# A change to a kernel

A Trainium2 kernel in Tile. Each change is traced through the code before it is run; then its result is given, and at the end why.

## The inputs

From the reference program:

~~~python
D_MODEL = 2048
BATCH = 1
SEQ = 256
DEPTH = 1
D_A = D_MODEL // 2
D_B = D_MODEL // 2
D_C = D_MODEL // 2
GROUP = 128
N_GROUPS_B = D_B // GROUP
CHUNK = 128
CONV_A = 3
CONV_C = 31
N_BRANCH = 3
D_FF = -(-8 * D_MODEL // (3 * 256)) * 256
LN_EPS = 1e-5
DEEPNORM_ALPHA = (2 * DEPTH) ** 0.25
DEEPNORM_BETA = (8 * DEPTH) ** -0.25
D_IN = 3 * D_A + 2 * D_B + 2 * D_C + N_BRANCH * D_MODEL
SPLITS = (D_A, 2 * D_A, 3 * D_A, 3 * D_A + D_B, 3 * D_A + 2 * D_B,
          3 * D_A + 2 * D_B + D_C, 3 * D_A + 2 * D_B + 2 * D_C)
kernel_name = "hybrid_gated_conv_sgu_conformer_deepnorm"
_first_inputs = setup_inputs
_narrow_inputs = setup_inputs
~~~

The reference program's inputs, by name, type and shape:

~~~text
x: float32 [1, 256, 2048]
ln_in_g: float32 [2048]
ln_in_b: float32 [2048]
w_in: float32 [1, 2048, 13312]
gate_bias: float32 [1, 6144]
conv_a_w: float32 [1, 3, 1024]
sg_ln_g: float32 [1, 1024]
sg_ln_b: float32 [1, 1024]
sg_w: float32 [1, 8, 128, 128]
sg_b: float32 [1, 8, 128]
cc_conv_w: float32 [1, 31, 1024]
cc_conv_b: float32 [1, 1024]
cc_ln_g: float32 [1, 1024]
cc_ln_b: float32 [1, 1024]
w_branch: float32 [1, 3, 1024, 2048]
w_out: float32 [1, 2048, 2048]
ln_mix_g: float32 [1, 2048]
ln_mix_b: float32 [1, 2048]
w_ffn_in: float32 [1, 2048, 11264]
w_ffn_out: float32 [1, 5632, 2048]
ln_ffn_g: float32 [1, 2048]
ln_ffn_b: float32 [1, 2048]
~~~

## The kernel

This version passes the check below. Parts that the changes do not touch are left out, as marked.

~~~python
from contextlib import ExitStack
import concourse.bass as bass
import concourse.tile as tile
from concourse import bass_utils, mybir
from concourse.masks import make_identity
from concourse._compat import with_exitstack
F32 = mybir.dt.float32
F32R = mybir.dt.float32r
BF16 = mybir.dt.bfloat16
AF = mybir.ActivationFunctionType
ALU = mybir.AluOpType
P = 128
D = 2048
S = 256
NT = S // P
DA = D // 2
KC = 31
KA = 3
DFF = 5632
EPS = 1e-5
ALPHA = 2.0 ** 0.25
NW = 512
KT = 2
RAW_BUFS = 4
SPLIT_BUFS = 7
DMA_AHEAD = 5
SPLIT_AHEAD = 3
DEFER = 2
BACKGROUND = 2
WARM = 16
SKEW = 5
POOL_SPLIT = (0,)
ACT_BLOCKS = (3, 2)
SKEW_IN = 4
SKEW_OUT = 6
# ... lines 36 to 41 stand in the diff
OFF_BU, OFF_BV = 3 * DA, 4 * DA
OFF_CA, OFF_CG = 5 * DA, 6 * DA
OFF_G = 7 * DA
@with_exitstack
def trunk_kernel(ctx: ExitStack, tc: tile.TileContext, x, ln_in_g, ln_in_b, w_in, gate_bias,
                 conv_a_w, sg_ln_g, sg_ln_b, sg_w, sg_b, cc_conv_w, cc_conv_b, cc_ln_g, cc_ln_b,
                 w_branch, w_out, ln_mix_g, ln_mix_b, w_ffn_in, w_ffn_out, ln_ffn_g, ln_ffn_b, out):
    nc = tc.nc
    PSUM = bass.MemoryType.PSUM
    const = ctx.enter_context(tc.tile_pool(name="const", bufs=1))
    wp = ctx.enter_context(tc.tile_pool(name="wp", bufs=SPLIT_BUFS))
    act = ctx.enter_context(tc.tile_pool(name="act", bufs=1))
    tmp = ctx.enter_context(tc.tile_pool(name="tmp", bufs=8))
    small = ctx.enter_context(tc.tile_pool(name="small", bufs=4))
    halves = [ctx.enter_context(tc.tile_pool(name=f"ps_half{i}", bufs=4, space=PSUM)) for i in range(2)]
    def acc_bank():
        return halves[0].tile([P, NW], F32, name="acc")
    def tp_bank():
        return blocks(halves[1].tile([P, NW], F32, name="acc"))
    x2d = x.rearrange("b s d -> (b s) d")
    out2d = out.rearrange("b s d -> (b s) d")
    def cols(j, w=NW):
        return slice(j * w, (j + 1) * w)
    def new_tmp():
        return tmp.tile([P, NW], F32, name="tmp")
    def blocks(ap):
        return ap.rearrange("p (b d) -> p b d", d=P)
    plan = []
    chunk = {}
    def add_chunk(key, src, n0, kt0, nk):
        chunk[key] = (len(plan), nk)
        for k in range(0, nk, KT):
            r0 = (kt0 + k) * P
            plan.append(src[r0:r0 + KT * P, n0:n0 + NW].rearrange("(k p) n -> p k n", p=P))
    block = {}
    fast = set()
    def add_block(key, src, n0, kt0, nk, pairs=0):
        rest = nk - 2 * pairs
        lead = min(LEAD, rest)
        steps, k = [("one", 2 * pairs + q) for q in range(lead)], 2 * pairs + lead
        for i in range(pairs):
            steps.append(("pair", i))
            upto = 2 * pairs + lead + (rest - lead) * (i + 1) // pairs
            steps.extend(("one", q) for q in range(k, upto))
            k = upto
        steps.extend(("one", q) for q in range(k, nk))
        block[key] = []
        for kind, q in steps:
            ks = (q,) if kind == "one" else (2 * q, 2 * q + 1)
            block[key].append((kind, q, len(plan)))
            if kind == "pair":
                fast.add(len(plan))
            for kk in ks:
                r0 = (kt0 + kk) * P
                plan.append(src[r0:r0 + P, n0:n0 + 2 * NW].rearrange("p (n c) -> p n c", c=NW))
    raw_t, split_t = {}, {}
    state = {"dma": 0, "split": 0}
    background = []
    def split_tile(t, n=KT):
        hi = wp.tile([P, KT, NW], F32R, name="whi")[:, 0:n, :]
        nc.scalar.copy(out=hi, in_=t)
        lo = wp.tile([P, KT, NW], F32R, name="wlo")[:, 0:n, :]
        nc.vector.tensor_tensor(out=lo, in0=t, in1=hi.bitcast(F32), op=ALU.subtract)
# ... lines 105 to 111 stand in the diff
        if ADDER:
            nc.gpsimd.dma_start(out=b12, in_=b22, accum_op=ALU.add)
        else:
            add(b12, b12, b22)
        add(ts[:, 1, :], ts[:, 0, :], b22)
        second = split_tile(t1)
        if ADDER:
            nc.scalar.copy(out=ts[:, 2, :], in_=ts[:, 1, :])
            nc.gpsimd.dma_start(out=ts[:, 2, :], in_=b21, accum_op=ALU.add)
        else:
            add(ts[:, 2, :], ts[:, 1, :], b21)
        low = split_tile(ts[:, 0:2, :])
        first = split_tile(t0)
        last = split_tile(ts[:, 2:3, :], 1)
# ... lines 126 to 137 left out
            hi = wp.tile([P, KT, NW], F32R, name="whi")
# ... lines 139 to 147 left out
        t = wp.tile([P, KT, NW], F32, name="wraw", bufs=RAW_BUFS)
# ... lines 149 to 154 left out
    def pump(i):
# ... lines 156 to 158 left out
            load_one()
        while state["split"] < min(len(plan), i + 1 + SPLIT_AHEAD) and may_split():
            split_one()
        for _ in range(min(BACKGROUND, len(background))):
            background.pop(0)()
    def mm_tile(ps, xh, xl, t, k, hi, lo, kk, first, last):
        ts = cols(t, P)
        nc.tensor.matmul(ps, lhsT=xh[:, k, ts], rhs=hi[:, kk, :], start=first, stop=False)
        nc.tensor.matmul(ps, lhsT=xh[:, k, ts], rhs=lo[:, kk, :], start=False, stop=False)
        nc.tensor.matmul(ps, lhsT=xl[:, k, ts], rhs=hi[:, kk, :], start=False, stop=last)
    deferred = []
    clock = [0]
    def defer(fn, after=DEFER):
        deferred.append((clock[0] + after, fn))
    def run_deferred():
        due = [f for at, f in deferred if at <= clock[0]]
        deferred[:] = [d for d in deferred if d[0] > clock[0]]
        for f in due:
            f()
    def gemm(key, xs, evac, skew=0):
        first_tile, nk = chunk[key]
        xh, xl = xs
        ps = [acc_bank() for _ in range(NT)]
        n = nk // KT
        for i in range(n + skew):
            if i < n:
                pump(first_tile + i)
            for t, ii in ((0, i), (1, i - skew)):
                if not 0 <= ii < n:
                    continue
                hi, lo = split_t[first_tile + ii]
                for kk in range(KT):
                    k = ii * KT + kk
                    mm_tile(ps[t], xh, xl, t, k, hi, lo, kk, k == 0, k == nk - 1)
                if ii == n - 1:
                    if t == NT - 1:
                        halves.reverse()
                    evac(t, ps[t])
            clock[0] += 1
            run_deferred()
        for i in range(n):
            split_t.pop(first_tile + i)
    def product(ps, a, b, first, last):
        (ah, al), (bh, bl) = a, b
        nc.tensor.matmul(ps, lhsT=ah, rhs=bh, start=first, stop=False)
        nc.tensor.matmul(ps, lhsT=ah, rhs=bl, start=False, stop=False)
        nc.tensor.matmul(ps, lhsT=al, rhs=bh, start=False, stop=last)
    def gemm_block(key, xs, evac, combos=None):
        steps = block[key]
        xh, xl = xs
        pairs = sum(kind == "pair" for kind, _, _ in steps)
        outs = {at: acc_bank() for at in ((0, 1), (1, 1), (0, 0), (1, 0))}
        adds, shared = {}, None
        def a_of(k, t):
            return xh[:, k, cols(t, P)], xl[:, k, cols(t, P)]
        def c_of(i, c):
            return combos[0][:, c, i, :], combos[1][:, c, i, :]
        for s_, (kind, q, tile_) in enumerate(steps):
            pump(tile_)
            b = split_t.pop(tile_)
            first, last = s_ == 0, s_ == len(steps) - 1
            if kind == "one":
                hi, lo = b
                for i, ((t, n), ps) in enumerate(outs.items()):
                    product(ps, a_of(q, t), (hi[:, n, :], lo[:, n, :]), first, last)
                    if last:
                        evac(i, t, n, ps, adds.get((t, n)))
            else:
                if q == 0:
                    shared = [halves[1].tile([P, NW], F32, name="acc") for _ in range(4)]
                p1, p5, p6, p7 = shared
                st, sp = q == 0, q == pairs - 1
                product(outs[0, 1], a_of(2 * q + 1, 0), b["b21"], first, last)
                product(outs[0, 0], c_of(q, 3), b["b22"], first, last)
                product(p5, c_of(q, 0), b["t1"], st, sp)
                product(p6, c_of(q, 1), b["t2"], st, sp)
                product(p1, a_of(2 * q, 0), b["b11"], st, sp)
                product(p7, c_of(q, 2), b["t3"], st, sp)
                product(outs[1, 1], a_of(2 * q + 1, 1), b["t4"], first, last)
                if sp:
                    c1, u, r, v, w = (new_tmp() for _ in range(5))
                    nc.scalar.copy(out=c1, in_=p1)
                    nc.vector.tensor_tensor(out=u, in0=p6, in1=c1, op=ALU.add)
                    nc.vector.tensor_tensor(out=r, in0=p5, in1=u, op=ALU.subtract)
                    nc.vector.tensor_tensor(out=v, in0=u, in1=p7, op=ALU.subtract)
                    nc.vector.tensor_tensor(out=w, in0=p7, in1=r, op=ALU.add)
                    adds = {(0, 1): c1, (1, 1): v, (0, 0): r, (1, 0): w}
            clock[0] += 1 if kind == "one" else 2
            run_deferred()
        halves.reverse()
    def transpose4(src):
        tp = tp_bank()
        for b in range(4):
            nc.tensor.transpose(out=tp[:, b, :], in_=src[:, b, :], identity=ident)
        return tp
    def split_to(dst, b0, t, src):
        h = dst[0][:, b0:b0 + 4, cols(t, P)]
        nc.scalar.copy(out=h, in_=src)
        nc.vector.tensor_tensor(out=dst[1][:, b0:b0 + 4, cols(t, P)], in0=src, in1=h.bitcast(F32),
                                op=ALU.subtract)
    def mean_rstd(stats, mv=None, rs=None):
        if mv is None:
            mv = small.tile([P, 2], F32, name="mv")
        nc.vector.bn_aggr(out=mv, in_=stats)
        r = small.tile([P, 1], F32, name="ve")
        nc.gpsimd.tensor_scalar(out=r, in0=mv[:, 1:2], scalar1=EPS, scalar2=None, op0=ALU.add)
        if rs is None:
            rs = small.tile([P, 1], F32, name="rstd")
        nc.gpsimd.tensor_tensor(out=rs, in0=r, in1=mhalf, op=ALU.pow)
        return mv[:, 0:1], rs
    def stats_tile(name, n):
        return [small.tile([P, n, 6], F32, name=f"{name}{t}", bufs=1) for t in range(NT)]
    wi = w_in[0]
    BR_A, BR_B, BR_C = 0, 1, 2
# ... lines 273 to 282 stand in the diff
    for nm, off in (("bv", OFF_BV), ("bu", OFF_BU)):
# ... lines 284 to 295 stand in the diff
            if f + 1 == f1:
                add_chunk(("fg", f), w_ffn_in[0], f * NW, 0, 16)
                add_chunk(("fu", f), w_ffn_in[0], DFF + f * NW, 0, 16)
                continue
            if f == 0:
                add_chunk(("fg", 0), w_ffn_in[0], 0, 0, 16)
                add_chunk(("fg", 1), w_ffn_in[0], NW, 0, 16)
            else:
                add_block(("fg", f), w_ffn_in[0], f * NW, 0, 16, S_PAIRS)
            add_block(("fu", f), w_ffn_in[0], DFF + f * NW, 0, 16, S_PAIRS)
        nk = (f1 - f0) * 4
        add_block(("fo", f0, 0), w_ffn_out[0], 0, f0 * 4, nk, H_PAIRS)
        if f1 * NW < DFF:
            add_block(("fo", f0, 1), w_ffn_out[0], 2 * NW, f0 * 4, nk, H_PAIRS)
        else:
            for j in (2, 3):
                add_chunk(("fo", f0, j), w_ffn_out[0], j * NW, f0 * 4, nk)
# ... lines 313 to 319 stand in the diff
    def load_x(t):
        for c0, c1 in ((0, 2 * NW), (2 * NW, 3 * NW), (3 * NW, 4 * NW)):
            nc.sync.dma_start(out=xt[t][:, c0:c1], in_=x2d[cols(t, P), c0:c1])
    load_x(0)
    load_one()
    load_x(1)
    load_one()
    ln_rows = xpool.tile([32, P], F32, name="ln_rows")
    rows = xpool.tile([64, P], F32, name="rows")
    cwrows = xpool.tile([KC + KA, DA], F32, name="cwrows")
    sgw = xpool.tile([P, 8, P], F32, name="sgw")
# ... lines 331 to 338 left out
    mv_in = [const.tile([P, 2], F32, name=f"mvin{t}") for t in range(NT)]
    rs_in = [const.tile([P, 1], F32, name=f"rsin{t}") for t in range(NT)]
    prm = const.tile([P, 96], F32, name="prm")
    PR_ING, PR_INB, PR_MG, PR_MB, PR_SGB, PR_CB, PR_CLG, PR_CLB = 0, 16, 32, 48, 64, 72, 80, 88
# ... lines 343 to 349 left out
    tp = tp_bank()
    nc.tensor.transpose(out=tp[:, 0, 0:32], in_=ln_rows, identity=ident[0:32, 0:32])
    nc.scalar.copy(out=prm[:, 0:32], in_=tp[:, 0, 0:32])
    def norm_transposed(dst, q, t, src, mu, rs, pg, pb, out_xhat, act=2, y=None):
        nc.vector.tensor_scalar(out=out_xhat, in0=src, scalar1=mu, scalar2=rs,
                                op0=ALU.subtract, op1=ALU.mult)
        tp = transpose4(blocks(out_xhat))
        y = blocks(new_tmp()) if y is None else y
        for b in range(4):
            g, bb = pcol(pg, 4 * q + b), pcol(pb, 4 * q + b)
            if b < act:
                nc.scalar.activation(out=y[:, b, :], in_=tp[:, b, :], func=AF.Identity, scale=g, bias=bb)
            else:
                nc.vector.tensor_scalar(out=y[:, b, :], in0=tp[:, b, :], scalar1=g, scalar2=bb,
                                        op0=ALU.mult, op1=ALU.add)
# ... lines 365 to 371 stand in the diff
            nc.vector.bn_stats(out=st[:, q, :], in_=xt[t][:, cols(q)])
# ... lines 373 to 379 stand in the diff
    x_norm(0, 1)
    split_one()
    x_norm(0, 2)
    x_ms.append(x_stats(1))
    for t, q in ((1, 0), (0, 3), (1, 1), (1, 2), (1, 3)):
        x_norm(t, q)
    for r0, n, src in ((PR_MG, 16, ln_mix_g[0]), (PR_MB, 16, ln_mix_b[0]), (PR_CB, 8, cc_conv_b[0]),
                       (PR_CLG, 8, cc_ln_g[0]), (PR_CLB, 8, cc_ln_b[0])):
        nc.sync.dma_start(out=rows[r0 - 32:r0 - 32 + n, :], in_=src.rearrange("(r p) -> r p", p=P))
    nc.sync.dma_start(out=rows[PR_SGB - 32:PR_SGB - 24, :], in_=sg_b[0])
    nc.sync.dma_start(out=cwrows[0:KC, :], in_=cc_conv_w[0])
    nc.sync.dma_start(out=cwrows[KC:KC + KA, :], in_=conv_a_w[0])
    nc.sync.dma_start(out=sgw, in_=sg_w[0].rearrange("g t s -> t g s"))
# ... lines 393 to 399 stand in the diff
        nc.tensor.transpose(out=tp[:, 0, 0:64], in_=rows, identity=ident[0:64, 0:64])
        nc.vector.tensor_copy(out=prm[:, 32:96], in_=tp[:, 0, 0:64])
        for b0 in range(0, 8, 2):
            tp = tp_bank()
            for b in range(2):
                nc.tensor.transpose(out=tp[:, b, 0:KC + KA], in_=cwrows[:, cols(b0 + b, P)],
                                    identity=ident[0:KC + KA, 0:KC + KA])
# ... lines 407 to 422 stand in the diff
            sig[t] = new_tmp()
            nc.scalar.activation(out=sig[t], in_=ps, func=AF.Sigmoid)
        gemm(("cg", j), xT, evac_cg, skew=SKEW_IN if j == 0 else 0)
        def evac_ca(t, ps):
            y = new_tmp()
            nc.vector.tensor_tensor(out=y, in0=ps, in1=sig[t], op=ALU.mult)
            def later():
                if t == 0:
                    st["pad"] = brp.tile([P, 4, KC - 1 + S], F32, name="pad", bufs=2)
                    nc.vector.memset(st["pad"][:, :, 0:KC - 1], 0.0)
                tp = transpose4(blocks(y))
                nc.scalar.copy(out=st["pad"][:, :, KC - 1 + t * P:KC - 1 + (t + 1) * P], in_=tp)
                if t == NT - 1:
                    queue_conv(st["pad"])
            defer(later)
        def queue_conv(pad):
            def tap(q, b):
                if q == 0 and b == 0:
                    st["cv"] = brp.tile([P, 4, S], F32, name="cv", bufs=2)
                cv, w_ = st["cv"], cw[:, 4 * j + b, q:q + 1]
# ... lines 443 to 448 left out
            def back():
                if not cc_tok:
                    cc_tok.extend(brp.tile([P, DA], F32, name="tok", bufs=2) for _ in range(NT))
                for t in range(NT):
                    tp = transpose4(st["cv"][:, :, cols(t, P)])
                    dst = cc_tok[t][:, cols(j)]
# ... lines 455 to 463 left out
    def finish_c(y):
        for t in range(NT):
            mu, rs = mean_rstd(cc_stats[t])
            nc.vector.tensor_scalar(out=cc_tok[t], in0=cc_tok[t], scalar1=mu, scalar2=rs,
                                    op0=ALU.subtract, op1=ALU.mult)
        for b0 in range(0, 8, 2):
            tp = tp_bank().rearrange("p (b t) d -> p b (t d)", b=2)
            for b in range(2):
                for t in range(NT):
                    nc.tensor.transpose(out=tp[:, b, cols(t, P)], in_=cc_tok[t][:, cols(b0 + b, P)],
                                        identity=ident)
            z, sg = new_tmp().rearrange("p (b s) -> p b s", b=2), new_tmp().rearrange("p (b s) -> p b s", b=2)
            for b in range(2):
                nc.vector.tensor_scalar(out=z[:, b, :], in0=tp[:, b, :], scalar1=pcol(PR_CLG, b0 + b),
                                        scalar2=pcol(PR_CLB, b0 + b), op0=ALU.mult, op1=ALU.add)
            nc.scalar.activation(out=sg, in_=z, func=AF.Sigmoid)
            nc.vector.tensor_tensor(out=z, in0=z, in1=sg, op=ALU.mult)
            h = y[0][:, b0:b0 + 2, :]
            nc.scalar.copy(out=h, in_=z)
# ... lines 483 to 489 stand in the diff
            nc.scalar.copy(out=vt[t, j], in_=ps)
            nc.vector.bn_stats(out=bst[t][:, j, :], in_=vt[t, j])
        gemm(("bv", j), xT, evac_bv)
    def norm_v(t, j, mu, rs):
        v = vt[t, j]
        return [lambda: nc.vector.scalar_tensor_tensor(out=v, in0=v, scalar=mu, in1=b_ln[0][:, cols(j)],
                                                       op0=ALU.subtract, op1=ALU.mult),
                lambda: nc.vector.scalar_tensor_tensor(out=v, in0=v, scalar=rs, in1=b_ln[1][:, cols(j)],
                                                       op0=ALU.mult, op1=ALU.add)]
    b_ms = [mean_rstd(bst[t]) for t in range(NT)]
    background[:0] = [f for j in range(2) for t in range(NT) for f in norm_v(t, j, *b_ms[t])]
    yb = new_y()
    for j in range(2):
        def evac_bu(t, ps, j=j):
            u = new_tmp()
            nc.scalar.copy(out=u, in_=ps)
# ... lines 506 to 512 stand in the diff
                                                   scalar=pcol(PR_SGB, 4 * j + b), in1=u[:, cols(b, P)],
                                                   op0=ALU.add, op1=ALU.mult)
                defer(lambda: split_to(yb, 4 * j, t, transpose4(blocks(u))), 3)
# ... lines 516 to 603 stand in the diff
        cwx.close()
        ffp = ctx.enter_context(tc.tile_pool(name="ffp", bufs=1))
# ... lines 606 to 660 stand in the diff
            cs = R[t][:, cols(j)]
            nc.vector.scalar_tensor_tensor(out=cs, in0=cs, scalar=ALPHA, in1=gj, op0=ALU.mult, op1=ALU.mult)
# ... lines 663 to 674 stand in the diff
        nc.scalar.activation(out=a, in_=c, func=AF.Sigmoid)
        nc.vector.tensor_tensor(out=a, in0=c, in1=a, op=ALU.mult)
# ... lines 677 to 694 stand in the diff
        if not last_part:
            return
        nc.vector.bn_stats(out=stf[t][:, j, :], in_=r_)
        if j < 3:
            return
        mu, rs = mean_rstd(stf[t])
        for q in range(4):
            r_ = R[t][:, cols(q)]
            nc.vector.scalar_tensor_tensor(out=r_, in0=r_, scalar=mu, in1=f_ln[0, q],
                                           op0=ALU.subtract, op1=ALU.mult)
            nc.vector.scalar_tensor_tensor(out=r_, in0=r_, scalar=rs, in1=f_ln[1, q],
# ... lines 706 to 712 stand in the diff
            if f == 0 or f + 1 == f1:
                for n in range(min(2, f1 - f)):
                    def evac_fg(t, ps, n=n):
                        gate[t, n] = silu(ps)
                    gemm(("fg", f + n), x2T, evac_fg, skew=SKEW if f + n == 0 else 0)
            else:
                def evac_fgb(i, t, n, ps, add):
                    gate[t, n] = silu(ps, add)
                gemm_block(("fg", f), x2T, evac_fgb, xS)
            if f < 4:
                for j in range(f, f + 2):
                    defer(lambda j=j: mix_residual(j), 2 + 2 * (j - f))
# ... lines 725 to 736 stand in the diff
                for i, src in enumerate((ln_ffn_g, ln_ffn_b)):
                    for q in range(4):
                        f_ln[i, q] = bcast(src, q)
                for j in (2, 3):
                    gemm(("fo", f0, j), hT, lambda t, ps, j=j: add_out(t, j, ps), skew=SKEW_OUT if j == 3 else 0)
            else:
                gemm_block(("fo", f0, b), hT, lambda i, t, n, ps, add, b=b: add_out(t, 2 * b + n, total(ps, add)), hS)
_INS = ["x", "ln_in_g", "ln_in_b", "w_in", "gate_bias", "conv_a_w", "sg_ln_g", "sg_ln_b", "sg_w", "sg_b",
        "cc_conv_w", "cc_conv_b", "cc_ln_g", "cc_ln_b", "w_branch", "w_out", "ln_mix_g", "ln_mix_b",
        "w_ffn_in", "w_ffn_out", "ln_ffn_g", "ln_ffn_b"]
_OUTS = [((1, 256, 2048), "float32")]
def kernel(**inputs):
# ... lines 749 to 755 left out
    for name in _INS:
        a = _np.ascontiguousarray(inputs[name])
        arrays[f"in_{name}_dram"] = a
        args.append(nc.dram_tensor(f"in_{name}_dram", a.shape, _mybir.dt.from_np(a.dtype), kind="ExternalInput").ap())
    for i, (shape, dtype) in enumerate(_OUTS):
        dt = _mybir.dt.from_np(_np.dtype(dtype))
        args.append(nc.dram_tensor(f"out_{i}_dram", shape, dt, kind="ExternalOutput").ap())
# ... lines 763 to 767 left out
~~~

## The check

Each version is built for the chip and then run in the instruction-level simulator with its race detector on. The run must end, and the outputs must be finite and agree with the reference within bounds. A version can fail by a data race, a semaphore race, a deadlock, NaN or inf, wrong values, a read of memory that it has not written, or a refusal by the build. The simulator fills memory that was never written with NaN and refuses most reads of bytes that still belong to an earlier tile. Tile gives a tile its slot at its first write; tiles of one tag take their slots in the order in which the code first writes them, while other ready work may be reordered; a deadlock over slots is found when the kernel is built.

## Change 1, to the kernel above

~~~diff
--- before.py
+++ after.py
@@ -36,6 +36,8 @@
 FF_PARTS = ((0, 4), (4, 8), (8, 11))
 S_PAIRS = 3
 H_PAIRS = 2
+SUMS_AT = 5
+X_PAIRS = 2
 LEAD = 6
 ADDER = False
 OFF_AB, OFF_AC, OFF_AH = 0, DA, 2 * DA
@@ -105,7 +107,7 @@
         return hi, lo
     def split_pair(t0, t1):
         b12, b11, b22, b21 = t0[:, 0, :], t0[:, 1, :], t1[:, 0, :], t1[:, 1, :]
-        ts = ffp.tile([P, 3, NW], F32, name="tsum", bufs=1)
+        ts = wp.tile([P, 3, NW], F32, name="tsum", bufs=1)
         def add(out, a, b):
             nc.vector.tensor_tensor(out=out, in0=a, in1=b, op=ALU.add)
         add(ts[:, 0, :], b11, b12)
@@ -273,10 +275,9 @@
     def plan_in(nm, off, j):
         add_chunk((nm, j), wi, off + j * NW, 0, 16)
     def plan_branch(n):
-        for j in range(4):
-            add_chunk(("g", n, j), wi, OFF_G + n * D + j * NW, 0, 16)
-        for j in range(4):
-            add_chunk(("p", n, j), w_branch[0, n], j * NW, 0, 8)
+        for b in range(2):
+            add_block(("g", n, b), wi, OFF_G + n * D + 2 * b * NW, 0, 16, X_PAIRS)
+            add_block(("p", n, b), w_branch[0, n], 2 * b * NW, 0, 8)
     for j in range(2):
         plan_in("cg", OFF_CG, j)
         plan_in("ca", OFF_CA, j)
@@ -284,12 +285,12 @@
         for j in range(2):
             plan_in(nm, off, j)
     plan_branch(BR_B)
-    for j in range(2):
-        for nm, off in (("ac", OFF_AC), ("ah", OFF_AH), ("ab", OFF_AB)):
-            plan_in(nm, off, j)
+    for nm, off in (("ac", OFF_AC), ("ah", OFF_AH), ("ab", OFF_AB)):
+        add_block(nm, wi, off, 0, 16, X_PAIRS)
     plan_branch(BR_A)
     plan_branch(BR_C)
-    for j in range(4):
+    add_block(("o", 0), w_out[0], 0, 0, 16, X_PAIRS)
+    for j in (2, 3):
         add_chunk(("o", j), w_out[0], j * NW, 0, 16)
     for f0, f1 in FF_PARTS:
         for f in range(f0, f1, 2):
@@ -313,7 +314,6 @@
     cwx = ExitStack()
     cwp = cwx.enter_context(tc.tile_pool(name="cwp", bufs=1))
     cw = cwp.tile([P, 8, KC + KA], F32, name="cw")
-    wT = cwp.tile([P, 8, P], F32, name="wT")
     xin = ExitStack()
     xpool = xin.enter_context(tc.tile_pool(name="xpool", bufs=1))
     xt = [xpool.tile([P, D], F32, name=f"x{t}") for t in range(NT)]
@@ -365,7 +365,22 @@
         split_to(dst, 4 * q, t, y)
     def new_xt(pool):
         return (pool.tile([P, 16, S], F32R, name="th"), pool.tile([P, 16, S], F32R, name="tl"))
+    def token_sums(dst, q, y0, y1, n):
+        a11, a12, a21, a22 = y0[:, 0:2 * n:2, :], y0[:, 1:2 * n:2, :], y1[:, 0:2 * n:2, :], y1[:, 1:2 * n:2, :]
+        xa, xb = (new_tmp().rearrange("p (c b d) -> p c b d", c=2, d=P)[:, :, 0:n, :] for _ in range(2))
+        x1, x2, x3, x4 = xa[:, 0], xa[:, 1], xb[:, 0], xb[:, 1]
+        for o, p_, q_, op in ((x1, a21, a22, ALU.subtract), (x2, x1, a11, ALU.subtract),
+                              (x3, a21, a11, ALU.subtract), (x4, a12, x2, ALU.add)):
+            nc.vector.tensor_tensor(out=o, in0=p_, in1=q_, op=op)
+        for c, o in ((0, xa), (2, xb)):
+            h = dst[0][:, c:c + 2, q:q + n, :]
+            nc.scalar.copy(out=h, in_=o)
+            nc.vector.tensor_tensor(out=dst[1][:, c:c + 2, q:q + n, :], in0=o, in1=h.bitcast(F32), op=ALU.subtract)
     xT = new_xt(act)
+    def new_sums():
+        return tuple(act.tile([P, 4, H_PAIRS, P], F32R, name=f"sum{i}") for i in range(2))
+    xTS = new_sums()
+    x_kept = [blocks(xpool.tile([P, NW], F32, name=f"xk{t}")) for t in range(NT)]
     def x_stats(t):
         st = small.tile([P, 4, 6], F32, name="st", bufs=2)
         for q in range(4):
@@ -373,7 +388,8 @@
         return mean_rstd(st, mv_in[t], rs_in[t])
     def x_norm(t, q):
         mu, rs = x_ms[t]
-        norm_transposed(xT, q, t, xt[t][:, cols(q)], mu, rs, PR_ING, PR_INB, new_tmp(), act=ACT_BLOCKS[t])
+        norm_transposed(xT, q, t, xt[t][:, cols(q)], mu, rs, PR_ING, PR_INB, new_tmp(), act=ACT_BLOCKS[t],
+                        y=x_kept[t] if q == 0 else None)
     x_ms = [x_stats(0)]
     split_one()
     x_norm(0, 0)
@@ -393,7 +409,7 @@
     br = ExitStack()
     brp = None
     cc_tok, cc_stats = [], stats_tile("cst", 2)
-    b_ln = []
+    b_ln, wT = [], []
     def more_params():
         nonlocal brp
         tp = tp_bank()
@@ -407,16 +423,18 @@
             nc.vector.tensor_copy(out=cw[:, b0:b0 + 2, :], in_=tp[:, 0:2, 0:KC + KA])
         nc.gpsimd.affine_select(out=sgw, in_=sgw, pattern=[[0, 8], [-1, P]], base=0, channel_multiplier=1,
                                 compare_op=ALU.is_ge, fill=0.0)
-        for b0 in range(0, 8, 4):
-            tp = transpose4(sgw[:, b0:b0 + 4, :])
-            nc.scalar.copy(out=wT[:, b0:b0 + 4, :], in_=tp)
+        tps = [transpose4(sgw[:, b0:b0 + 4, :]) for b0 in range(0, 8, 4)]
         xin.close()
         brp = br.enter_context(tc.tile_pool(name="brp", bufs=1))
+        wT.append(blocks(brp.tile([P, D], F32, name="merged0")[:, 0:DA]))
+        for i, tp in enumerate(tps):
+            nc.scalar.copy(out=wT[0][:, 4 * i:4 * i + 4, :], in_=tp)
         for src in (sg_ln_g, sg_ln_b):
             t_ = brp.tile([P, DA], F32, name="tok", bufs=2)
             nc.scalar.dma_start(out=t_, in_=src[0:1].broadcast_to([P, DA]))
             b_ln.append(t_)
-    defer(more_params)
+    defer(lambda: token_sums(xTS, 0, x_kept[0], x_kept[1], X_PAIRS), SUMS_AT)
+    defer(more_params, SUMS_AT + 1)
     def branch_c_chunk(j):
         sig, st = {}, {}
         def evac_cg(t, ps):
@@ -483,7 +501,7 @@
             nc.vector.tensor_tensor(out=y[1][:, b0:b0 + 2, :], in0=z, in1=h.bitcast(F32), op=ALU.subtract)
     def new_y():
         return (brp.tile([P, 8, S], F32R, name="yh"), brp.tile([P, 8, S], F32R, name="yl"))
-    vt = {(t, j): brp.tile([P, NW], F32, name="gate", bufs=8) for t in range(NT) for j in range(2)}
+    vt = {(t, j): brp.tile([P, NW], F32, name="gate", bufs=4) for t in range(NT) for j in range(2)}
     bst = stats_tile("bst", 2)
     for j in range(2):
         def evac_bv(t, ps, j=j):
@@ -506,7 +524,7 @@
             def later():
                 mx = tp_bank()
                 for b in range(4):
-                    nc.tensor.matmul(mx[:, b, :], lhsT=wT[:, 4 * j + b, :], rhs=vt[t, j][:, cols(b, P)],
+                    nc.tensor.matmul(mx[:, b, :], lhsT=wT[0][:, 4 * j + b, :], rhs=vt[t, j][:, cols(b, P)],
                                      start=True, stop=True)
                 for b in range(4):
                     nc.vector.scalar_tensor_tensor(out=u[:, cols(b, P)], in0=mx[:, b, :],
@@ -516,88 +534,119 @@
             defer(later, 3 + t)
         gemm(("bu", j), xT, evac_bu)
     merged = [brp.tile([P, D], F32, name=f"merged{t}") for t in range(NT)]
-    def branch(n, y, first, prepare=None, mT=None):
-        gates = {}
-        for j in range(4):
-            gb = brp.tile([P, NW], F32, name="gb", bufs=2)
-            o = n * D + j * NW
-            nc.scalar.dma_start(out=gb, in_=gate_bias[0:1, o:o + NW].broadcast_to([P, NW]))
-            def evac_g(t, ps, j=j, gb=gb):
-                g = brp.tile([P, NW], F32, name="gate", bufs=8)
-                nc.vector.tensor_tensor(out=g, in0=ps, in1=gb, op=ALU.add)
+    def total(ps, add):
+        if add is None:
+            return ps
+        c = new_tmp()
+        nc.vector.tensor_tensor(out=c, in0=ps, in1=add, op=ALU.add)
+        return c
+    def to_left(dst, sums, k, t, a, after):
+        def go():
+            tp = transpose4(blocks(a))
+            if k > 0:
+                split_to(dst, 4 * k, t, tp)
+                return
+            y = kept[t] = blocks(new_tmp())
+            nc.scalar.copy(out=y, in_=tp)
+            split_to(dst, 0, t, y)
+            if t == NT - 1:
+                defer(lambda: token_sums(sums, 0, kept[0], kept[1], H_PAIRS), 1)
+        defer(go, after)
+    kept = {}
+    def branch(n, y, first, mT=None):
+        for b in range(2):
+            gates = {}
+            gb = [brp.tile([P, NW], F32, name="gb", bufs=2) for _ in range(2)]
+            for i in range(2):
+                o = n * D + (2 * b + i) * NW
+                nc.scalar.dma_start(out=gb[i], in_=gate_bias[0:1, o:o + NW].broadcast_to([P, NW]))
+            def evac_g(i, t, h, ps, add):
+                g = gates[t, h] = brp.tile([P, NW], F32, name="gate", bufs=4)
+                nc.vector.tensor_tensor(out=g, in0=total(ps, add), in1=gb[h], op=ALU.add)
                 nc.scalar.activation(out=g, in_=g, func=AF.Sigmoid)
-                gates[j, t] = g
-            gemm(("g", n, j), xT, evac_g)
-            if j == 1 and prepare is not None:
-                defer(prepare)
-        if mT is not None:
-            mT.extend(new_xt(act))
-        for j in range(4):
-            def evac_p(t, ps, j=j):
+            gemm_block(("g", n, b), xT, evac_g, xTS)
+            if b == 1 and mT is not None:
+                mT.extend(new_xt(act))
+                mTS.extend(new_sums())
+                later = late[:]
+                late.clear()
+                for i, f in enumerate(later):
+                    f(DEFER + i)
+            def evac_p(i, t, h, ps, add):
+                j = 2 * b + h
                 m = merged[t][:, cols(j)]
+                z = gates[t, h]
                 if first:
-                    nc.vector.tensor_tensor(out=m, in0=ps, in1=gates[j, t], op=ALU.mult)
+                    nc.vector.tensor_tensor(out=m, in0=ps, in1=z, op=ALU.mult)
                 else:
-                    z = gates[j, t]
                     nc.vector.tensor_tensor(out=z, in0=ps, in1=z, op=ALU.mult)
                     nc.vector.tensor_tensor(out=m, in0=m, in1=z, op=ALU.add)
                 if mT is not None:
-                    defer(lambda: split_to(mT, 4 * j, t, transpose4(blocks(m))), 2)
-            gemm(("p", n, j), y, evac_p)
-    branch(BR_B, yb, True)
+                    def move(after):
+                        to_left(mT, mTS, j, t, m, after)
+                    if b == 0:
+                        late.append(move)
+                    else:
+                        move(DEFER + i)
+            gemm_block(("p", n, b), y(), evac_p)
+    late, mTS = [], []
+    branch(BR_B, lambda: yb, True)
     ya = new_y()
-    def branch_a_chunk(j):
-        ac, st = {}, {}
-        def evac_ac(t, ps):
-            ac[t] = new_tmp()
-            nc.scalar.copy(out=ac[t], in_=ps)
-        gemm(("ac", j), xT, evac_ac)
-        def evac_ah(t, ps):
-            u = ac[t]
-            nc.vector.tensor_tensor(out=u, in0=ps, in1=u, op=ALU.mult)
-            def later():
-                if t == 0:
-                    st["pad"] = brp.tile([P, 4, KC - 1 + S], F32, name="pad", bufs=2)
-                    nc.vector.memset(st["pad"][:, :, 0:KA - 1], 0.0)
-                tp = transpose4(blocks(u))
-                pad = st["pad"]
-                nc.scalar.copy(out=pad[:, :, KA - 1 + t * P:KA - 1 + (t + 1) * P], in_=tp)
-                if t < NT - 1:
-                    return
-                cv = st["cv"] = brp.tile([P, 4, S], F32, name="cv", bufs=2)
-                for q in range(KA):
-                    for b in range(4):
-                        w_ = cw[:, 4 * j + b, KC + q:KC + q + 1]
-                        if q == 0:
-                            nc.vector.tensor_scalar(out=cv[:, b, :], in0=pad[:, b, 0:S], scalar1=w_,
-                                                    scalar2=None, op0=ALU.mult)
-                        else:
-                            nc.vector.scalar_tensor_tensor(out=cv[:, b, :], in0=pad[:, b, q:q + S], scalar=w_,
-                                                           in1=cv[:, b, :], op0=ALU.mult, op1=ALU.add)
-            defer(later)
-        gemm(("ah", j), xT, evac_ah)
-        def evac_ab(t, ps):
+    ac, pads, cvs = {}, {}, {}
+    def evac_ac(i, t, h, ps, add):
+        a = ac[t, h] = brp.tile([P, NW], F32, name="gate", bufs=4)
+        if add is None:
+            nc.scalar.copy(out=a, in_=ps)
+        else:
+            nc.vector.tensor_tensor(out=a, in0=ps, in1=add, op=ALU.add)
+    gemm_block("ac", xT, evac_ac, xTS)
+    def evac_ah(i, t, h, ps, add):
+        u = ac[t, h]
+        nc.vector.tensor_tensor(out=u, in0=total(ps, add), in1=u, op=ALU.mult)
+        def later():
+            if h not in pads:
+                pads[h] = brp.tile([P, 4, KC - 1 + S], F32, name="pad", bufs=2)
+                nc.vector.memset(pads[h][:, :, 0:KA - 1], 0.0)
+            pad = pads[h]
+            tp = transpose4(blocks(u))
+            nc.scalar.copy(out=pad[:, :, KA - 1 + t * P:KA - 1 + (t + 1) * P], in_=tp)
+            if t < NT - 1:
+                return
+            cv = cvs[h] = brp.tile([P, 4, S], F32, name="cv", bufs=2)
+            for q in range(KA):
+                for b in range(4):
+                    w_ = cw[:, 4 * h + b, KC + q:KC + q + 1]
+                    if q == 0:
+                        nc.vector.tensor_scalar(out=cv[:, b, :], in0=pad[:, b, 0:S], scalar1=w_,
+                                                scalar2=None, op0=ALU.mult)
+                    else:
+                        nc.vector.scalar_tensor_tensor(out=cv[:, b, :], in0=pad[:, b, q:q + S], scalar=w_,
+                                                       in1=cv[:, b, :], op0=ALU.mult, op1=ALU.add)
+        defer(later, DEFER + i)
+    gemm_block("ah", xT, evac_ah, xTS)
+    def evac_ab(i, t, h, ps, add):
+        a = total(ps, add)
+        if add is None:
             a = new_tmp()
             nc.scalar.copy(out=a, in_=ps)
-            def later():
-                tp = transpose4(blocks(a))
-                z = blocks(a)
-                nc.vector.tensor_tensor(out=z, in0=tp, in1=st["cv"][:, :, cols(t, P)], op=ALU.mult)
-                split_to(ya, 4 * j, t, z)
-            defer(later)
-        gemm(("ab", j), xT, evac_ab)
-    for j in range(2):
-        branch_a_chunk(j)
-    branch(BR_A, ya, False)
+        def later():
+            tp = transpose4(blocks(a))
+            z = blocks(a)
+            nc.vector.tensor_tensor(out=z, in0=tp, in1=cvs[h][:, :, cols(t, P)], op=ALU.mult)
+            split_to(ya, 4 * h, t, z)
+        defer(later, DEFER + i)
+    gemm_block("ab", xT, evac_ab, xTS)
+    branch(BR_A, lambda: ya, False)
     while background:
         background.pop(0)()
     yc, mT = [], []
     def prepare_c():
         yc.extend(new_y())
         finish_c(yc)
-    branch(BR_C, yc, False, prepare_c, mT)
+    defer(prepare_c, 8)
+    branch(BR_C, lambda: yc, False, mT)
     ffp = None
-    R, x2T, xS, hS, kept = [], [], [], [], {}
+    R, x2T, xS = [], [], []
     def open_ffn():
         nonlocal ffp
         br.close()
@@ -606,55 +655,45 @@
         x2T.extend(new_xt(ffp))
         R.extend(ffp.tile([P, D], F32, name=f"R{t}") for t in range(NT))
         xS.extend(ffp.tile([P, 4, S_PAIRS, P], F32R, name=f"xS{i}") for i in range(2))
-        hS.extend(ffp.tile([P, 4, H_PAIRS, P], F32R, name=f"hS{i}") for i in range(2))
-    defer(open_ffn)
+    defer(open_ffn, 1)
     def bcast(src, j):
         t_ = new_tmp()
         nc.scalar.dma_start(out=t_, in_=src[0:1, cols(j)].broadcast_to([P, NW]))
         return t_
     stm = stats_tile("stm", 4)
     lg2, lb2 = (a.rearrange("(o d) -> o d", o=1) for a in (ln_in_g, ln_in_b))
+    res = {}
+    def residual(j):
+        gj, bj = bcast(lg2, j), bcast(lb2, j)
+        for t in range(NT):
+            xr = res[t, j] = R[t][:, cols(j)]
+            nc.sync.dma_start(out=xr, in_=x2d[cols(t, P), cols(j)])
+            nc.vector.scalar_tensor_tensor(out=xr, in0=xr, scalar=mv_in[t][:, 0:1], in1=gj,
+                                           op0=ALU.subtract, op1=ALU.mult)
+            nc.vector.scalar_tensor_tensor(out=xr, in0=xr, scalar=rs_in[t], in1=bj,
+                                           op0=ALU.mult, op1=ALU.add)
+    def evac_o(t, j, ps, add=None):
+        dst = R[t][:, cols(j)]
+        nc.vector.scalar_tensor_tensor(out=dst, in0=dst, scalar=ALPHA, in1=total(ps, add),
+                                       op0=ALU.mult, op1=ALU.add)
+        nc.vector.bn_stats(out=stm[t][:, j, :], in_=dst)
+        if j < 3:
+            return
+        mu, rs = mean_rstd(stm[t])
+        for q in range(4):
+            r_ = R[t][:, cols(q)]
+            y = None
+            if 2 * q < S_PAIRS:
+                y = kept[t, q] = blocks(ffp.tile([P, NW], F32, name="a", bufs=4))
+            norm_transposed(x2T, q, t, r_, mu, rs, PR_MG, PR_MB, r_, y=y)
+        if t == NT - 1:
+            for q in range((S_PAIRS + 1) // 2):
+                defer(lambda q=q: token_sums(xS, 2 * q, kept[0, q], kept[1, q], min(2, S_PAIRS - 2 * q)), 6 + q)
     for j in range(4):
-        res = {}
-        def residual(j=j, res=res):
-            gj, bj = bcast(lg2, j), bcast(lb2, j)
-            for t in range(NT):
-                xr = new_tmp()
-                nc.sync.dma_start(out=xr, in_=x2d[cols(t, P), cols(j)])
-                nc.vector.scalar_tensor_tensor(out=xr, in0=xr, scalar=mv_in[t][:, 0:1], in1=gj,
-                                               op0=ALU.subtract, op1=ALU.mult)
-                nc.vector.scalar_tensor_tensor(out=xr, in0=xr, scalar=rs_in[t], in1=bj,
-                                               op0=ALU.mult, op1=ALU.add)
-                res[t] = xr
-        def evac_o(t, ps, j=j, res=res):
-            dst = R[t][:, cols(j)]
-            nc.vector.scalar_tensor_tensor(out=dst, in0=res[t], scalar=ALPHA, in1=ps,
-                                           op0=ALU.mult, op1=ALU.add)
-            nc.vector.bn_stats(out=stm[t][:, j, :], in_=dst)
-            if j == 3:
-                mu, rs = mean_rstd(stm[t])
-                for q in range(4):
-                    r_ = R[t][:, cols(q)]
-                    y = None
-                    if 2 * q < S_PAIRS:
-                        y = kept[t, q] = blocks(ffp.tile([P, NW], F32, name="a", bufs=4))
-                    norm_transposed(x2T, q, t, r_, mu, rs, PR_MG, PR_MB, r_, y=y)
-                if t == NT - 1:
-                    for q in range((S_PAIRS + 1) // 2):
-                        defer(lambda q=q: token_sums(xS, 2 * q, kept[0, q], kept[1, q], min(2, S_PAIRS - 2 * q)), 6 + q)
-        defer(residual)
-        gemm(("o", j), mT, evac_o, skew=SKEW if j == 3 else 0)
-    def token_sums(dst, q, y0, y1, n):
-        a11, a12, a21, a22 = y0[:, 0:2 * n:2, :], y0[:, 1:2 * n:2, :], y1[:, 0:2 * n:2, :], y1[:, 1:2 * n:2, :]
-        xa, xb = (new_tmp().rearrange("p (c b d) -> p c b d", c=2, d=P)[:, :, 0:n, :] for _ in range(2))
-        x1, x2, x3, x4 = xa[:, 0], xa[:, 1], xb[:, 0], xb[:, 1]
-        for o, p_, q_, op in ((x1, a21, a22, ALU.subtract), (x2, x1, a11, ALU.subtract),
-                              (x3, a21, a11, ALU.subtract), (x4, a12, x2, ALU.add)):
-            nc.vector.tensor_tensor(out=o, in0=p_, in1=q_, op=op)
-        for c, o in ((0, xa), (2, xb)):
-            h = dst[0][:, c:c + 2, q:q + n, :]
-            nc.scalar.copy(out=h, in_=o)
-            nc.vector.tensor_tensor(out=dst[1][:, c:c + 2, q:q + n, :], in0=o, in1=h.bitcast(F32), op=ALU.subtract)
+        defer(lambda j=j: residual(j), 7 + 2 * j)
+    gemm_block(("o", 0), mT, lambda i, t, h, ps, add: evac_o(t, h, ps, add), mTS)
+    for j in (2, 3):
+        gemm(("o", j), mT, lambda t, ps, j=j: evac_o(t, j, ps), skew=SKEW if j == 3 else 0)
     def mix_residual(j):
         gj, bj = bcast(ln_mix_g, j), bcast(ln_mix_b, j)
         for t in range(NT):
@@ -663,12 +702,6 @@
             nc.vector.scalar_tensor_tensor(out=cs, in0=bj, scalar=ALPHA, in1=cs, op0=ALU.mult, op1=ALU.add)
     stf = stats_tile("stf", 4)
     f_ln = {}
-    def total(ps, add):
-        if add is None:
-            return ps
-        c = new_tmp()
-        nc.vector.tensor_tensor(out=c, in0=ps, in1=add, op=ALU.add)
-        return c
     def silu(ps, add=None):
         c = total(ps, add)
         a = ffp.tile([P, NW], F32, name="a", bufs=4)
@@ -677,18 +710,6 @@
         return a
     def gated(a, ps, add=None):
         nc.vector.tensor_tensor(out=a, in0=total(ps, add), in1=a, op=ALU.mult)
-    def to_hT(hT, k, t, a, after):
-        def go():
-            tp = transpose4(blocks(a))
-            if k > 0:
-                split_to(hT, 4 * k, t, tp)
-                return
-            y = kept[t] = blocks(new_tmp())
-            nc.scalar.copy(out=y, in_=tp)
-            split_to(hT, 0, t, y)
-            if t == NT - 1:
-                defer(lambda: token_sums(hS, 0, kept[0], kept[1], H_PAIRS), 1)
-        defer(go, after)
     def add_out(t, j, ps):
         r_ = R[t][:, cols(j)]
         nc.vector.tensor_tensor(out=r_, in0=r_, in1=ps, op=ALU.add)
@@ -706,7 +727,7 @@
                                            op0=ALU.mult, op1=ALU.add)
             (nc.sync, nc.scalar)[q % 2].dma_start(out=out2d[cols(t, P), cols(q)], in_=r_)
     for f0, f1 in FF_PARTS:
-        hT = new_xt(act)
+        hT, hS = new_xt(act), new_sums()
         last_part = f1 * NW == DFF
         for f in range(f0, f1, 2):
             gate = {}
@@ -725,12 +746,12 @@
             if f + 1 == f1:
                 def evac_fu(t, ps):
                     gated(gate[t, 0], ps)
-                    to_hT(hT, f - f0, t, gate[t, 0], DEFER + t)
+                    to_left(hT, hS, f - f0, t, gate[t, 0], DEFER + t)
                 gemm(("fu", f), x2T, evac_fu)
             else:
                 def evac_fub(i, t, n, ps, add):
                     gated(gate[t, n], ps, add)
-                    to_hT(hT, f + n - f0, t, gate[t, n], DEFER + i)
+                    to_left(hT, hS, f + n - f0, t, gate[t, n], DEFER + i)
                 gemm_block(("fu", f), x2T, evac_fub, xS)
         for b in range(2):
             if b == 1 and last_part:
~~~

### Trace

1. Hunks in order.
 - Constants: `SUMS_AT = 5`, `X_PAIRS = 2`.
 - `split_pair`: tag `tsum` moves from `ffp` to `wp`.
 - Plan: g, ac/ah/ab and the first half of o become blocks with 2 pairs; p becomes a block with none.
 - `wT` leaves `cwp` and is placed on tag `merged0` of `brp`.
 - `token_sums` moves up; tags `sum0`/`sum1` appear in `act`, `x_kept` in `xpool`.
 - `more_params` is deferred 6 ticks; `gate` falls from 8 slots to 4.
 - Branches and branch A use `gemm_block`; `to_left`, `late` and `mTS` fill `mT`.
 - `prepare_c` is deferred 8 ticks and `open_ffn` 1.
 - The residual is built in `R`; `hS` comes from `new_sums`.

2. Space, in bytes per partition.
 - `wp`: 7×4096×2 + 4×4096 + 6144 = 79872.
 - `act`: 32768 + 8192 = 40960. `tmp`: 16384.
 - `const`, `small` and `cw`, as far as printed: about 3360.
 - `brp`: merged 16384, tok 8192, gate 8192, gb 4096, pad 9152, cv 8192, yh/yl 16384, in all 70592.
 - The sum is about 211168, against 224 − 16, about 208 KiB, the usable figure the Trainium skill's SBUF page gives. It fits by about 1.6 KiB unless left-out lines allocate more.
 - The FFN phase holds 32768 + 16384 + 12288 + 8192 = 69632 in `ffp`, less than `brp`.

3. The first sums. `x_kept[t]` is written through `y=x_kept[t] if q == 0` for both t before any gemm. `token_sums` runs at clock 5 and `more_params` at clock 6, so the sums are traced before `xin.close()`. `y0[:, 0:4:2, :]` has 2 blocks, and `xTS` is [P,4,2,P], which matches `X_PAIRS`. Its first reader is branch B's first pair, much later. Closed.

4. Does `wT` on `merged0` get overwritten? Its last reads are in `later` of bu j=1, due 3 and 4 ticks after that evacuation. `merged[0]` is first written by branch B's `evac_p`, at least 16 ticks on. With one slot, that write waits for the release of `wT`.

5. `gate` with 4 slots: four `vt`, then four gates per b, then four `ac`. `gates[t, h]` is last read in `evac_p` of the same b, before the next four are written. The `ac` tiles are last read by transposes in the lead steps of the ab block. No cycle here.

6. Steps of a block with nk=16 and 2 pairs: rest = 12, lead = 6. The order is ones 4..9, pair 0, ones 10..12, pair 1, ones 13..15. The clock after them is 6, 8, 11, 13, 16. At pair 0, `shared = [halves[1].tile(...) for _ in range(4)]` takes all four slots of the half from which `tp_bank` also draws. They are first read at pair 1: `nc.scalar.copy(out=c1, in_=p1)` and the four adds after it. So for the code between pair 0 and pair 1 no transpose bank is free.

7. Which deferred work falls in that window?
 - bu j=1: `later` comes at G+2 and G+3 of branch B's first g block and its nested `defer(..., 3)` at G+5 and G+6; pair 0 is traced only after G+6.
 - `evac_ah` and `evac_ab`: `DEFER + i` is traced after steps 1 to 4 of the next block, inside the lead.
 - `to_left` from the last p block: due at c0+9 to c0+12 while o begins at c0+8, again inside the lead.
 - `residual(j)` at 7, 9, 11 and 13 takes `tmp` tiles, but writes them by DMA with no PSUM source.

8. `defer(prepare_c, 8)` is left. It is queued at clock X after branch A, and branch C's first g block begins at X. Six ones bring the clock to X+6; pair 0 adds 2, giving X+8. `run_deferred()` then traces `finish_c` right after pair 0, with `shared` already first written and not yet read.

9. Does `finish_c` merely wait? Its first bank, `tp = tp_bank()...`, needs one of the four held slots, so its transposes wait until a shared bank is released. Other matmuls, pair 1 included, write banks already held and may go ahead. Then come `z, sg = new_tmp()...` and `tensor_scalar(out=z[:, b, :], in0=tp[:, b, :], ...)`: the first write of `z`, a tile of tag `tmp`, depends on that transpose.

10. The release of `shared` at pair 1 goes through `c1, u, r, v, w = (new_tmp() for _ in range(5))`, also of tag `tmp` and written later in the code. Tiles of one tag are first written in code order, so `c1` may not be written before `z` and `sg`. The chain is: `z` needs `tp`; `tp` needs a slot of `halves[1]`; every such slot is held by p1, p5, p6 or p7. p1 is released only by the copy into `c1`; p6 is read into `u`, which also reads `c1`; p5 and p7 are read with `u`. And `c1` comes after `z`. This is a closed cycle. Eight `tmp` slots do not break it, since the obstacle is order and not number.

11. Could a shared bank be free, or `tp_bank` draw from the other half? `gemm_block` reverses `halves` only at its end, and `outs` holds all four slots of `halves[0]`. Neither opens the ring.

12. Timing of `mT`, with c0 the clock after C's second g block. The late moves for j=1 and j=0 run at c0+2 to c0+5 and their sums at c0+6, before o reads `mTS`. `mT` blocks 8..11 are complete after o's step 3, while q=8 is read at step 4. `mT` takes the slot of `xT` after the last g block. Closed.

13. `defer(open_ffn, 1)` is queued at c0+8 and runs at c0+9, yet `to_left` still transposes `merged` at c0+10 to c0+12, after `br.close()`. Are those reads protected? If each release depends on all accessors, as Tile's release pass is described, the writes of `R` wait for them. Whether tracing refuses a tile of a closed pool, the printed lines do not show. It remains a second risk.

14. Ranking: the slot cycle in branch C holds on every schedule and would be met when slots are assigned during the build. The reads after `br.close()` are only a possible refusal or race. The forecast is a deadlock over the PSUM half and the `tmp` tag, caused by tracing `finish_c` between the two pairs.

Verdict before the run: it deadlocks (chance of passing: 13 in 100).

### Result

The version deadlocked.

~~~text
DeadlockException: Deadlock detected!
Tile gb_5637 (needed by I-5639, InstDMACopy from kernel.py::562) is waiting for a slot of tag 'gb' (without tag= or offset=, a tile's tag is its name) of pool 'brp' (bufs=2); all of that tag's slots are held by gb_5063, gb_5064.
Tile acc_5239 (needed by I-5240, InstMatmult from kernel.py::491) is waiting for a slot of tag 'acc' (without tag= or offset=, a tile's tag is its name) of pool 'ps_half0' (bufs=4); all of that tag's slots are held by acc_5198, acc_5199, acc_5200, acc_5201.
Tile whi_5559 (needed by I-5560, InstTensorCopy from kernel.py::104) is waiting for a slot of tag 'whi' (without tag= or offset=, a tile's tag is its name) of pool 'wp' (bufs=7); all of that tag's slots are held by whi_5409, whi_5427, whi_5445, whi_5487, whi_5505, whi_5523, whi_5541.
Tile wraw_5593 (needed by I-5594, InstDMACopy from kernel.py::151) is waiting for a slot of tag 'wraw' (without tag= or offset=, a tile's tag is its name) of pool 'wp' (bufs=4); all of that tag's slots are held by wraw_5521, wraw_5539, wraw_5557, wraw_5575.
If the tiles on a line above must be live at the same time, raise bufs= for their tag or give some of them another tag.
  line 784, in kernel: with _tile.TileContext(nc) as tc:
~~~

## Trying a fix

Steps 8 to 10 found it: acc_5239, the first bank of `finish_c`, waits in ps_half0, whose four slots acc_5198 to acc_5201 are p1, p5, p6 and p7. The gb, whi and wraw lines stall behind it. `prepare_c` must be traced before pair 0.

~~~diff
--- before.py
+++ after.py
@@ -644,5 +644,5 @@
         yc.extend(new_y())
         finish_c(yc)
-    defer(prepare_c, 8)
+    defer(prepare_c, 6)
     branch(BR_C, lambda: yc, False, mT)
     ffp = None
~~~

Six lead steps bring the clock to X+6, so `finish_c` is traced before `shared`, and its banks and `tmp` tiles come first and are released without pair 1. `yc` is filled before the first p block reads it. No space is added. The remaining risks are a fault past branch C that the deadlock hid, chiefly the `merged` reads after `br.close()`, and the tight SBUF total. Tracing had already finished, so a refusal there is unlikely. Chance of passing: 80 in 100.

The patched version passed the check.

The run confirms that tracing `finish_c` at X+6 ends the deadlock, and it reports no race over `merged`; the patched version was not run on a chip. The patch cures the fault and gives up only two ticks of delay. "must be traced before pair 0" is too strong: `y()` is called at X+16, so tick 13, after pair 1, keeps clear of the window too, though no run tested it.

## Why change 1 failed

The rule that decides is that tiles of one tag are first written in code order, as the check states, and a tile keeps its slot until its last use. The slots of pair 0 are freed only by code traced at pair 1, so code traced between the two may not first write a `tmp` tile if that write has to wait for a bank of that half. A call that first writes its `tmp` tile without waiting for a bank does not close this ring.

Before the change, branch C's g chunks went through `gemm`, which takes no shared banks, so no tick there lay in such a window. The `tmp` half of the ring follows from that rule and not from the message.

On a chip. The build stops while the instructions are being ordered, so no program exists and nothing reaches a chip.

The trace in hindsight. The forecast was right. Steps 6 and 8 to 10 decided it, and they hold.

Recounted: the clock marks 6, 8, 11, 13, 16; the 70592 bytes of `brp`; the total of 211168 against about 208 KiB. Step 2 rests on an estimate of about 3360 bytes for partly printed pools; the patched version allocates the same tiles and was built, so they fit.

Step 13's doubt, `merged` read after `br.close()`, is settled for the check: the patched version keeps `defer(open_ffn, 1)`, and its run reported no refusal and no race.

To carry over. When a block holds every slot of a PSUM tag over several steps, count the tick of each deferred call and look for any that takes a bank inside that window. Then check whether the code that frees the banks first writes a tile of a tag which the waiting call must write earlier, and can write only once it has its bank.
